# Feed-forward block: RMSNorm row factor moved from the token scaling to after the first matmul, with ReLU on VectorE and squaring on ScalarE

A Trainium2 kernel in raw Bass, reviewed for correctness before it was run.

## The reference

~~~python
import jax, jax.numpy as jnp
from jax import lax
import numpy as np
D_MODEL = 1024
BATCH = 1
SEQ = 512
DEPTH = 1
HEAD_DIM = 64
SB_HEADS = 8
SA_HEADS = 8
SA_KV_HEADS = 2
IDX_HEADS = 8
IDX_DIM = 32
TOPK_MAX = 256
Q_BLOCK = 128
D_FF = 4 * D_MODEL
EPS = 1e-6
SB_W = SB_HEADS * HEAD_DIM
SA_QW = SA_HEADS * HEAD_DIM
SA_KVW = SA_KV_HEADS * HEAD_DIM
IDX_QW = IDX_HEADS * IDX_DIM
SPLIT_SIZES = (SB_W, SB_W, SB_W, SA_QW, SA_KVW, SA_KVW, IDX_QW, IDX_DIM, IDX_HEADS, D_MODEL, D_MODEL)
PROJ_W = SB_W * 3 + SA_QW + 2 * SA_KVW + IDX_QW + IDX_DIM + IDX_HEADS + 2 * D_MODEL
kernel_name = "hybrid_stickbreak_dsa_gated_block"
def _rmsnorm(x, g):
    xf = x.astype(jnp.float32)
    xf = xf * lax.rsqrt(jnp.mean(xf * xf, axis=-1, keepdims=True) + EPS)
    return (xf * g.astype(jnp.float32)).astype(x.dtype)
def _split_cols(p):
    offs = np.cumsum(SPLIT_SIZES)[:-1].tolist()
    return jnp.split(p, offs, axis=-1)
def _stick_breaking(q, k, v):
    B, S, H, D = q.shape
    nblk = S // Q_BLOCK
    scale = D ** -0.5
    key_pos = jnp.arange(S)
    def block(i):
        qb = lax.dynamic_slice_in_dim(q, i * Q_BLOCK, Q_BLOCK, axis=1)
        z = jnp.einsum('bthd,bshd->bhts', qb, k,
                       preferred_element_type=jnp.float32) * scale
        qpos = i * Q_BLOCK + jnp.arange(Q_BLOCK)
        causal = key_pos[None, :] < qpos[:, None]
        log_beta = jax.nn.log_sigmoid(z)
        log_1mb = jnp.where(causal, jax.nn.log_sigmoid(-z), 0.0)
        later = lax.cumsum(log_1mb, axis=3, reverse=True) - log_1mb
        attn = jnp.where(causal, jnp.exp(log_beta + later), 0.0)
        return jnp.einsum('bhts,bshd->bthd', attn.astype(v.dtype), v)
    out = lax.map(block, jnp.arange(nblk))
    return out.transpose(1, 0, 2, 3, 4).reshape(B, S, H * D)
def _gather_rows(a, idx):
    return jax.vmap(lambda ab, ib: ab[ib])(a, idx)
def _dsa_attention(q, k, v, q_idx, k_idx, w_idx, slopes, top_k):
    B, S, Hq, D = q.shape
    Hkv = k.shape[2]
    G = Hq // Hkv
    Hi, Di = q_idx.shape[2], q_idx.shape[3]
    nblk = S // Q_BLOCK
    key_pos = jnp.arange(S)
    slopes_g = slopes.reshape(Hkv, G)
    def block(i):
        start = i * Q_BLOCK
        qpos = start + jnp.arange(Q_BLOCK)
        qb = lax.dynamic_slice_in_dim(q, start, Q_BLOCK, axis=1)
        qib = lax.dynamic_slice_in_dim(q_idx, start, Q_BLOCK, axis=1)
        wb = lax.dynamic_slice_in_dim(w_idx, start, Q_BLOCK, axis=1)
        rel = jnp.einsum('bthd,bsd->bths', qib, k_idx,
                         preferred_element_type=jnp.float32) * (Di ** -0.5)
        score = jnp.einsum('bth,bths->bts', wb.astype(jnp.float32), jax.nn.relu(rel))
        score = jnp.where(key_pos[None, None, :] <= qpos[None, :, None], score, -jnp.inf)
        _, idx = lax.top_k(score, top_k)
        valid = idx <= qpos[None, :, None]
        k_sel = _gather_rows(k, idx)
        v_sel = _gather_rows(v, idx)
        qg = qb.reshape(B, Q_BLOCK, Hkv, G, D)
        s = jnp.einsum('btgrd,btkgd->btgrk', qg, k_sel,
                       preferred_element_type=jnp.float32) * (D ** -0.5)
        dist = (qpos[None, :, None] - idx).astype(jnp.float32)
        s = s - slopes_g[None, None, :, :, None] * dist[:, :, None, None, :]
        s = jnp.where(valid[:, :, None, None, :], s, -jnp.inf)
        p = jax.nn.softmax(s, axis=-1)
        o = jnp.einsum('btgrk,btkgd->btgrd', p.astype(v.dtype), v_sel)
        return o.reshape(B, Q_BLOCK, Hq * D)
    out = lax.map(block, jnp.arange(nblk))
    return out.transpose(1, 0, 2, 3).reshape(B, S, Hq * D)
def setup_inputs(seed: int = 0) -> dict:
    key = jax.random.key(seed)
    ks = jax.random.split(key, 16)
    L = DEPTH
    def nrm(k, shape, fan_in):
        return jax.random.normal(k, shape, jnp.float32) * (fan_in ** -0.5)
    def gain(k, shape):
        return 1.0 + 0.02 * jax.random.normal(k, shape, jnp.float32)
    return {
        "x": jax.random.normal(ks[0], (BATCH, SEQ, D_MODEL), jnp.float32),
        "norm_mix": gain(ks[1], (L, D_MODEL)),
        "w_in": nrm(ks[2], (L, D_MODEL, PROJ_W), D_MODEL),
        "q_norm_sb": gain(ks[3], (L, HEAD_DIM)),
        "k_norm_sb": gain(ks[4], (L, HEAD_DIM)),
        "q_norm_sa": gain(ks[5], (L, HEAD_DIM)),
        "k_norm_sa": gain(ks[6], (L, HEAD_DIM)),
        "w_branch_sb": nrm(ks[7], (L, SB_W, D_MODEL), SB_W),
        "w_branch_sa": nrm(ks[8], (L, SA_QW, D_MODEL), SA_QW),
        "w_out": nrm(ks[9], (L, D_MODEL, D_MODEL), D_MODEL),
        "norm_mlp": gain(ks[10], (L, D_MODEL)),
        "w_ff1": nrm(ks[11], (L, D_MODEL, D_FF), D_MODEL),
        "w_ff2": nrm(ks[12], (L, D_FF, D_MODEL), D_FF),
    }
def reference(x, norm_mix, w_in, q_norm_sb, k_norm_sb, q_norm_sa, k_norm_sa,
              w_branch_sb, w_branch_sa, w_out, norm_mlp, w_ff1, w_ff2):
    B, S, _ = x.shape
    top_k = min(TOPK_MAX, S // 4)
    slopes = jnp.exp2(-8.0 * jnp.arange(1, SA_HEADS + 1, dtype=jnp.float32) / SA_HEADS)
    for l in range(DEPTH):
        h = _rmsnorm(x, norm_mix[l])
        proj = h @ w_in[l]
        (q_sb, k_sb, v_sb, q_sa, k_sa, v_sa,
         q_ix, k_ix, w_ix, g_sb, g_sa) = _split_cols(proj)
        q_sb = _rmsnorm(q_sb.reshape(B, S, SB_HEADS, HEAD_DIM), q_norm_sb[l])
        k_sb = _rmsnorm(k_sb.reshape(B, S, SB_HEADS, HEAD_DIM), k_norm_sb[l])
        v_sb = v_sb.reshape(B, S, SB_HEADS, HEAD_DIM)
        o_sb = _stick_breaking(q_sb, k_sb, v_sb)
        q_sa = _rmsnorm(q_sa.reshape(B, S, SA_HEADS, HEAD_DIM), q_norm_sa[l])
        k_sa = _rmsnorm(k_sa.reshape(B, S, SA_KV_HEADS, HEAD_DIM), k_norm_sa[l])
        v_sa = v_sa.reshape(B, S, SA_KV_HEADS, HEAD_DIM)
        q_ix = q_ix.reshape(B, S, IDX_HEADS, IDX_DIM)
        w_ix = w_ix * (IDX_HEADS ** -0.5)
        o_sa = _dsa_attention(q_sa, k_sa, v_sa, q_ix, k_ix, w_ix, slopes, top_k)
        merged = (jax.nn.sigmoid(g_sb) * (o_sb @ w_branch_sb[l])
                  + jax.nn.sigmoid(g_sa) * (o_sa @ w_branch_sa[l]))
        x = x + merged @ w_out[l]
        h2 = _rmsnorm(x, norm_mlp[l])
        x = x + jnp.square(jax.nn.relu(h2 @ w_ff1[l])) @ w_ff2[l]
    return x
_drawn_inputs = setup_inputs
def setup_inputs(seed=0):
    import zlib
    import numpy as np
    out = dict(_drawn_inputs(seed))
    spreads = {}
    factors = {'q_norm_sb': 8.0, 'k_norm_sb': 8.0, 'q_norm_sa': 8.0, 'k_norm_sa': 8.0, 'norm_mlp': 3.367}
    for name, (base, spread) in spreads.items():
        noise = np.random.default_rng([zlib.crc32(name.encode()), seed]).standard_normal(out[name].shape)
        drawn = base * np.exp(spread * noise) if base else spread * noise
        out[name] = __import__('jax').numpy.asarray(drawn.astype(out[name].dtype))
    for name, factor in factors.items():
        out[name] = (out[name] * factor).astype(out[name].dtype)
    return out
~~~

## The kernel before

This version passed the check below.

Parts that the change does not touch are left out, as marked.

~~~python
from contextlib import ExitStack
import concourse.bass as bass
from concourse import mybir
ALU = mybir.AluOpType
ACT = mybir.ActivationFunctionType
AX = mybir.AxisListType
F32 = mybir.dt.float32
F32R = mybir.dt.float32r
I32 = mybir.dt.int32
BF16 = mybir.dt.bfloat16
P = 128
S = 512
D = 1024
FF = 4 * D
TB = S // P
KD = D // P
HD = 64
SBH = 8
SAH, SAKV = 8, 2
GQ = SAH // SAKV
IXH, IXD = 8, 32
TOPK = min(256, S // 4)
EPS = 1e-6
MASKED = -1e30
TAKEN = -3e38
C_QSB, C_KSB, C_VSB, C_QSA, C_KVI = 0, 512, 1024, 1536, 2048
C_KW = 2560
C_GATE = 2600
RAW, CUT, SLAB = 4, 2, 2048
GROUPS = [C_KVI, C_QSB, C_KSB, C_QSA, C_VSB]
KVI, QSB, KSB, QSA, VSB = range(5)
SL_PROJ = 0
SL_GATE = SL_PROJ + 2 * len(GROUPS)
SL_BR = SL_GATE + 8
SL_OUT = SL_BR + 4
SL_FF = SL_OUT + 4
FG = 8
A11, S2, A12, S1, S4, S3, A22 = range(7)
HI = [A11, A12, S1, S2, S3, S4, A22]
LAST_BANK = [0, 1, 4, 5, 6, 7, 2, 3]
ZCOL = [0, 512, 1024, 896]
ZW = 1280
WARM = (2, 7)
def block_kernel(nc, x, norm_mix, w_in, q_norm_sb, k_norm_sb, q_norm_sa, k_norm_sa,
                 w_branch_sb, w_branch_sa, w_out, norm_mlp, w_ff1, w_ff2, out):
    ctx = ExitStack()
    with ctx:
        def sb(name, shape, dt, where=ctx):
            return where.enter_context(nc.sbuf_tensor(name, shape, dt))
        def sem(name):
            return ctx.enter_context(nc.semaphore(name))
# ... lines 52 to 116 left out
        SQ = 8
# ... lines 118 to 120 left out
        h11, h21, h12, h22 = (t[:, :, a:a + 256] for t in (hid_e, hid_o) for a in (0, 256))
        sums = qo_sb[:, 4:8, :].rearrange("p q (j t) -> p q j t", j=2)
        sum_of = {S1: sums[:, 0], S2: sums[:, 1], S3: sums[:, 2], S4: sums[:, 3]}
        left = {A11: h11, A12: h12, A22: h22, **sum_of}
        left_hi, left_lo = (t[:, 0:7, :].rearrange("p q (j t) -> p q j t", j=2) for t in (a_hi, a_lo))
        raw_f, raw_w = [raw[:, (SL_FF + j) % RAW, :] for j in (0, 1)], [raw[:, (SL_FF + j) % RAW, :] for j in (2, 3)]
        b11, b12, b21, b22 = (r.rearrange("p (j n c) -> p n j c", j=2, n=2)[:, n] for r in raw_w for n in (0, 1))
        def pair(t):
            return t.rearrange("p (j c) -> p j c", j=2)
        t1, t2 = (pair(qT_sa[:, 2 * j:2 * j + 2, :].rearrange("p a b -> p (a b)")) for j in (0, 1))
        t3, t4 = pair(slot(10, 2)), t2
        right = {A11: b11, S2: t2, A12: b21, S1: t1, S4: b22, S3: t3, A22: t4}
        zsum = [slot(8), slot(9)]
        home3 = [(pair(cut3_hi[:, a:a + 1024]), pair(cut3_lo[:, a:a + 1024])) for a in (0, 1024)] + [
            (pair(home_hi[:, :]), pair(home_lo[:, :]))]
        home4 = [(pair(cut_hi[:, s, a:a + 1024]), pair(cut_lo[:, s, a:a + 1024])) for s in range(2) for a in (0, 1024)]
        home = [home3[j] for j in (1, 2, 0, 1, 2, 0, 2)]
        last_right = [b11, b21, b12, b22]
        home_last = [home4[0], home4[1], home3[1], home3[0]]
        tok = [slot(0), slot(1)]
        kw_sb = slot(6)
        lg_flat = lg[:, :, :].rearrange("p a b -> p (a b)")
        q_parts = [t[:, 0:2 * S].rearrange("p (a b) -> p a b", a=2) for t in (sp_hi, sp_lo)]
        k_parts = [slot(3).bitcast(F32R), slot(4).bitcast(F32R)]
        q_in, k_in = gates[:, 8:16, :], slot(5)
# ... lines 146 to 152 left out
        MOFF = [0, 128, 384, 768]
# ... lines 154 to 159 left out
        ps = ctx.enter_context(nc.psum_tensor("ps", [P, 8 * S], F32))
# ... lines 161 to 180 left out
        ident_done = sem("ident_done")
        const_made = sem("const_made")
        const_cut = sem("const_cut")
        dist_done = sem("dist_done")
        mask0 = sem("mask0")
        gain_t = sem("gain_t")
        gain_ready = sem("gain_ready")
        kw_hi_done = sem("kw_hi_done")
        kw_cut = sem("kw_cut")
        row_sq = sem("row_sq")
        row_ready = sem("row_ready")
        row_scaled = sem("row_scaled")
        nt_done = sem("nt_done")
        nt_hi = sem("nt_hi")
        nt_cut = sem("nt_cut")
        proj_done = sem("proj_done")
        sq_done = sem("sq_done")
        ss_done = sem("ss_done")
        hr_done = sem("hr_done")
        proj_out = sem("proj_out")
        tr_done = sem("tr_done")
        tr_out = sem("tr_out")
        kix_done = sem("kix_done")
        kix_out = sem("kix_out")
        qix_hi = sem("qix_hi")
# ... lines 206 to 324 left out
        def stationary_weights(i, k, nk, col, dst, rhs_hi, rhs_lo, start, stop):
# ... lines 326 to 329 left out
            return nc.tensor.matmul(dst, w_lo, rhs_hi, start=False, stop=stop)
        def moving_weights(i, k, dst, l_hi, l_lo, start, stop):
            w_hi, w_lo = cut_slot(i, cut_hi, k, 4), cut_slot(i, cut_lo, k, 4)
            nc.tensor.matmul(dst, l_hi, w_hi, start=start, stop=False)
# ... lines 334 to 340 left out
        def _(sp):
# ... lines 342 to 378 left out
            for m in range(TB):
                sp.wait_ge(mg_cut, 4 * (m // 2) + 4)
                if m == 2:
                    sp.dma_start(mlp_gain, norm_mlp.to_broadcast([P, D])).then_inc(mlp_gain_in, 16)
                sp.dma_start(xres[:, m, :], x_d[m * P:(m + 1) * P, :]).then_inc(x2_in[m], 16)
            def load_f(n, half):
                j = (SL_FF + half) % RAW
# ... lines 386 to 402 left out
            load_f(1, 1)
            def load_round(g, f0=True, rest=True):
                if f0:
                    sp.wait_ge(f_lo, 2 * g + 3)
# ... lines 407 to 419 left out
            for u in range(8):
                n, m = divmod(u, TB)
                sp.wait_ge(x_final, u + 1)
                sp.dma_start(out[0, m * P:(m + 1) * P, n * 512:(n + 1) * 512],
                             xres[:, m, n * 512:(n + 1) * 512]).then_inc(y_out, 16)
            sp.wait_ge(y_out, 16 * 8)
        @block.gpsimd
        def _(pool):
# ... lines 428 to 452 left out
            for g in range(4):
# ... lines 454 to 467 left out
                if g == QSB:
                    link(pool.iota(dist_i, pattern=[[-1, S]], base=S - P, channel_multiplier=1))
                    pool.tensor_copy(dist[:, :], dist_i).then_inc(dist_done, 1)
                    link(pool.memset(topmask[0], 0.0))
                    pool.affine_select(out=topmask[0], in_=topmask[0], compare_op=ALU.is_ge, fill=MASKED, base=0,
# ... lines 473 to 475 left out
            for n in range(32):
# ... lines 477 to 485 left out
                else:
                    pool.wait_ge(bias_done, n)
                    pool.tensor_scalar(bias, sa_bias[(n - 1) % 4][:, 0:w], 2.0 ** (sa_head(n - 1) - sa_head(n)), None,
                                       ALU.mult).then_inc(bias_done, 1)
            for f in range(8):
                pool.wait_ge(br_out, 8 * (f // 4) + 4 + f % 4 + 1)
# ... lines 492 to 494 left out
            def left_low(g, q):
                pool.wait_ge(l_hi, 7 * g + HI.index(q) + 1)
                return pool.tensor_tensor(left_lo[:, q], left[q], left_hi[:, q].bitcast(F32), ALU.subtract).then_inc(l_lo, 1)
            def left_parts(g, first=False):
                if not first:
                    pool.wait_ge(l_lo, 7 * g)
                    pool.wait_ge(s_made, 4 * g)
                pool.wait_ge(f1_sq, 4 * g + 4)
                pool.tensor_tensor(sum_of[S1], h21, h22, ALU.add).then_inc(s_made, 1)
                left_low(g, A11)
                pool.wait_ge(s_made, 4 * g + 1)
                pool.tensor_tensor(sum_of[S2], sum_of[S1], h11, ALU.subtract).then_inc(s_made, 1)
                left_low(g, S2)
                pool.tensor_tensor(sum_of[S3], h11, h21, ALU.subtract).then_inc(s_made, 1)
                pool.wait_ge(s_made, 4 * g + 2)
                pool.tensor_tensor(sum_of[S4], h12, sum_of[S2], ALU.subtract).then_inc(s_made, 1)
                for q in (A12, S1, S4, S3, A22):
                    left_low(g, q)
# ... lines 513 to 515 left out
            for c in range(4):
                pool.wait_ge(hid_hi, c + 1)
                pool.tensor_tensor(left_lo[:, c], pair(hid[:, c, :]), left_hi[:, c].bitcast(F32), ALU.subtract).then_inc(hid_lo, 1)
        @block.scalar
        def _(act):
            A = nc.scalar.activation
            def norm_square(m, src, junk):
                A(junk, src, ACT.Square, accum_out=row_ss[:, m:m + 1]).then_inc(row_sq, 1)
            def norm_hi(u, dst):
                m, hf = divmod(u % 8, 2)
                act.wait_ge(nt_done, u + 1)
                A(dst[:, 4 * hf:4 * hf + 4, m * P:(m + 1) * P],
                  bank(4 + u % 2).rearrange("p (a b) -> p a b", a=4), ACT.Copy).then_inc(nt_hi, 1)
            def act_half(i):
                act.wait_ge(half_in[i], 16)
                A(cut_slot(i, cut_hi, 0, 2), raw[:, i, 0:SLAB // 2], ACT.Copy).then_inc(half_hi, 1)
            nc.scalar.preload_act_table_set("natural_log_exp_and_others")
            for m in range(TB):
# ... lines 534 to 552 left out
            act.wait_ge(gain_t, 1)
            A(gain[:, :], bank(7, 0, 4), ACT.Copy).then_inc(gain_ready, 1)
            act.wait_ge(gain_ready, 1)
            for j in (0, 2):
                A(gain[:, j:j + 1], gain[:, j:j + 1], ACT.Copy, scale=HD ** -0.5).then_inc(gain_ready, 1)
            act.wait_ge(kw_in, 16)
            A(kw_hi, kw_raw, ACT.Copy).then_inc(kw_hi_done, 1)
            def square(n):
                g, m = divmod(n, TB)
                act.wait_ge(proj_done, n + 1)
                if n >= 1:
                    act.wait_ge(ss_done, n)
                w = P if g == KVI else S
                A(slot(2)[:, 0:w], bank(m, 0, w), ACT.Square).then_inc(sq_done, 1)
            def turned(n):
                g, m = divmod(n, TB)
                act.wait_ge(tr_done, n + 1)
                b, t = 4 + n % 2, slice(m * P, (m + 1) * P)
                if g == KVI:
                    A(k_sa[:, t], bank(b, 0, P), ACT.Copy, scale=gain[:, 3:4])
                    A(q_parts[0][:, :, t], bank(b, P, 3 * P).rearrange("p (a b) -> p a b", a=2),
                      ACT.Copy).then_inc(qix_hi, 1)
                else:
                    dst, gj = {QSB: (q_sb, 0), KSB: (kT_sb, 1), QSA: (qT_sa, 2)}[g]
                    A(dst[:, :, t], bank(b).rearrange("p (a b) -> p a b", a=4), ACT.Copy,
                      scale=gain[:, gj:gj + 1]).then_inc(tr_out, 1)
            def index_start():
                act.wait_ge(wT_done, 1)
                A(w_tok[:, :, :], bank(7, 0, TB * IXH).rearrange("p (a b) -> p a b", a=TB), ACT.Copy,
                  scale=IXH ** -0.5).then_inc(w_ready, 1)
                act.wait_ge(ix_stacked, 20 * 16)
                A(q_stack[:, 0:4, :], q_in[:, 0:4, :], ACT.Copy).then_inc(ix_ready, 1)
            def index_relus(part):
                for u in range(4 * part, 4 * part + 4):
                    w = (u // 8 + 2) * P
                    act.wait_ge(rel_done, u + 1)
                    if u >= 2:
                        act.wait_ge(score_done, u - 1)
                    A(rel[u % 2][:, 0:w], bank(6 + u % 2, 0, w), ACT.Relu, scale=IXD ** -0.5).then_inc(relu_done, 1)
            for g in range(5):
                if g == KVI:
# ... lines 594 to 616 left out
            def decay(h):
# ... lines 618 to 622 left out
                act.wait_ge(act_self, 2 * h + 1)
                A(buf, buf, ACT.Exp, scale=-1.0).then_inc(act_self, 1)
            def log_of_decay(h):
                buf = lg[:, h % 2, :]
                act.wait_ge(act_self, 2 * h + 2)
                A(buf, buf, ACT.Ln, bias=1.0).then_inc(ln_done, 1)
            def gate_out(f):
                act.wait_ge(gate_done, f + 1)
                A(gates[:, f, :], bank(7), ACT.Exp, scale=-1.0).then_inc(gate_exp, 1)
            glns = [0]
            def gate_sigmoid(f):
# ... lines 634 to 636 left out
                act.wait_ge(gate_ln, glns[0])
                A(gates[:, f, :], gates[:, f, :], ACT.Exp, scale=-1.0).then_inc(gsb_ready if f < 8 else gsa_ready, 1)
            for c in range(SBH // 2):
                if c:
# ... lines 641 to 652 left out
            for n in range(32 + 2):
# ... lines 654 to 658 left out
                if n >= 2:
# ... lines 660 to 666 left out
                    A(pT[u % 2][:, q % 2, 0:b + 1, q % 4 // 2, :],
                      bank(2 + q % 2, 0, (b + 1) * P).rearrange("p (a b) -> p a b", b=P), ACT.Copy).then_inc(pt_out, 1)
                    if q % 4 == 3 and q < 31:
                        gate_out(8 + q // 4)
# ... lines 671 to 679 left out
            for c in range(8):
                if c == 4:
                    act.wait_ge(osa_out, 8)
                A(b_hi[:, c, :], (oT_sb if c < 4 else qT_sa)[:, c % 4, :], ACT.Copy).then_inc(o_hi, 1)
            gate_out(15)
            gate_sigmoid(15)
            act_cut(SL_BR + 1)
            for q in range(4):
                if q < 4:
                    act_cut(SL_BR + 2 + q)
                if q % 2:
                    for j in range(4):
                        f = 4 * (q // 2) + j
                        act.wait_ge(mg_sum, f + 1)
                        A(a_hi[:, f, :], gates[:, f, :], ACT.Copy).then_inc(mg_hi, 1)
            act_cut(SL_OUT + 2)
            act_cut(SL_OUT + 3)
            def f_high(n, half):
                act.wait_ge(*ff_arrived(half, n))
                A(ff_slab(n, half)[0], raw_f[half], ACT.Copy).then_inc(f_hi, 1)
            f_high(0, 0)
            for m in range(TB + 1):
                if m < TB:
                    act.wait_ge(wo_out, 4 + m + 1)
                    act.wait_ge(row_sq, TB + m)
                    norm_square(TB + m, xres[:, m, :], slot(14, 2))
                if m >= 1:
                    norm_hi(8 + 2 * (m - 1), b_hi)
                    norm_hi(9 + 2 * (m - 1), b_hi)
            def relu(n, c, first=False):
                act.wait_ge(f1_done, 4 * n + c + 1)
                if not first:
                    act.wait_ge(s_made, 4 * (n - 1) + (3 if c % 2 == 0 else 4))
                    act.wait_ge(l_lo, 7 * (n - 1) + (1 if c % 2 == 0 else 7))
                A(hid[:, c, :], bank(6 + c % 2), ACT.Relu).then_inc(f1_relu, 1)
            def left_high(n, q, first=False):
                if q in (A11, A12, A22):
                    act.wait_ge(f1_sq, 4 * n + 4)
                else:
                    act.wait_ge(s_made, 4 * n + q_made[q])
                if not first:
                    act.wait_ge(prod_done, prod_end(n - 1, q))
                A(left_hi[:, q], left[q], ACT.Copy).then_inc(l_hi, 1)
            q_made = {S1: 1, S2: 2, S3: 3, S4: 4}
            t_turn = {S1: 1, S3: 2, S2: 3, A22: 4}
            home_of = {A11: (-1, S1), S2: (-1, A22), A12: (-1, S3), S1: (0, A11), S4: (0, S2), S3: (0, A12), A22: (0, S4)}
            def right_high(g, q, first=False):
# ... lines 727 to 730 left out
                if first and q in (A11, A12):
                    act.wait_ge(f1_done, 2)
                elif not (first and q == S2):
                    back, user = home_of[q]
                    act.wait_ge(prod_done, prod_end(g + back, user))
                A(home[q][0], right[q], ACT.Copy).then_inc(r_hi, 1)
            def hidden_high(c):
                act.wait_ge(f1_sq, 4 * (FG - 1) + c + 1)
                act.wait_ge(prod_done, prod_end(FG - 2, c))
                A(left_hi[:, c], pair(hid[:, c, :]), ACT.Copy).then_inc(hid_hi, 1)
            def last_high(u):
                act.wait_ge(*ff_arrived(2 + u % 2, FG - 1))
                if u < 2:
                    act.wait_ge(f1_done, 4 * (FG - 1) + 2)
                else:
                    act.wait_ge(prod_done, prod_end(FG - 2, (S1, S3)[u - 2]))
                A(home_last[u][0], last_right[u], ACT.Copy).then_inc(last_hi, 1)
            act.wait_ge(wo_done, 8)
            f_high(0, 1)
            relu(0, 0, first=True)
            relu(0, 1, first=True)
            f_high(1, 0)
            relu(0, 2, first=True)
            right_high(0, A11, first=True)
            relu(0, 3, first=True)
            left_high(0, A11, first=True)
            def act_round(g, first=False, final=False):
                right_high(g, S2, first)
                for q in (A12, S1, S2):
                    left_high(g, q, first)
                right_high(g, A12, first)
                act.wait_ge(f1_done, 4 * g + 4)
                f_high(g + 1, 1)
                relu(g + 1, 0)
                for q in (S3, S4, A22):
                    left_high(g, q, first)
                right_high(g, S1)
                right_high(g, S4)
                if final:
                    hidden_high(0)
                relu(g + 1, 1)
            def act_round_end(g):
                act.wait_ge(f1_done, 4 * (g + 1) + 2)
                f_high(g + 2, 0)
                right_high(g, S3)
                relu(g + 1, 2)
                right_high(g, A22)
                right_high(g + 1, A11)
                relu(g + 1, 3)
                left_high(g + 1, A11)
            def act_last_end(g):
                last_high(0)
                hidden_high(1)
                right_high(g, S3)
                relu(g + 1, 2)
                last_high(1)
                last_high(2)
                hidden_high(2)
                right_high(g, A22)
                last_high(3)
                relu(g + 1, 3)
                hidden_high(3)
            act_round(0, first=True)
            act_round_end(0)
            with act.Fori(1, FG - 2) as g:
                act_round(g)
                act_round_end(g)
            act_round(FG - 2, final=True)
            act_last_end(FG - 2)
        @block.vector
        def _(dve):
            count = [0]
            def link(ins):
# ... lines 804 to 806 left out
            V = nc.vector
# ... lines 808 to 812 left out
            V.tensor_copy(mask_b, mask_f).then_inc(const_cut, 1)
            def norm_scale(m, dst, src, g):
                dve.wait_ge(row_ready, m + 1)
                V.scalar_tensor_tensor(out=dst, in0=src, scalar=row_r[:, m:m + 1], in1=g,
                                       op0=ALU.mult, op1=ALU.mult).then_inc(row_scaled, 1)
            def norm_lo(u, hi, lo):
                m, hf = divmod(u % 8, 2)
# ... lines 820 to 845 left out
            def topk_steps():
                for b in range(1, TB):
                    dve.wait_ge(causal_done, b)
                    for r in range(TOPK // 8):
# ... lines 850 to 852 left out
                        yield
                    V.tensor_scalar(topmask[b], topmask[b], TAKEN * 0.5, MASKED, ALU.is_gt, ALU.mult).then_inc(mask_ready, 1)
                    yield
            steps = topk_steps()
# ... lines 857 to 867 left out
            def head_scaled(n):
# ... lines 869 to 877 left out
                if g == QSA:
                    V.tensor_tensor(tok[n % 2].rearrange("p (r g d) -> p g r d", g=2, d=HD),
                                    bank(m).rearrange("p (g r d) -> p g r d", g=2, d=HD),
                                    r.rearrange("p (g r) -> p g r", g=2).unsqueeze(3).to_broadcast([P, 2, 4, HD]),
                                    ALU.mult).then_inc(proj_out, 1)
                else:
                    V.tensor_tensor(tok[n % 2][:, 0:nh * HD].rearrange("p (h d) -> p h d", d=HD),
                                    bank(m, 0, nh * HD).rearrange("p (h d) -> p h d", d=HD),
                                    r.unsqueeze(2).to_broadcast([P, nh, HD]), ALU.mult).then_inc(proj_out, 1)
            def index_scores(part):
                for u in range(4 * part, 4 * part + 4):
# ... lines 889 to 891 left out
                    if h == 0:
                        V.tensor_scalar(topmask[b], src, wgt, None, ALU.mult).then_inc(score_done, 1)
                    else:
                        dve.wait_ge(score_done, u)
                        V.scalar_tensor_tensor(out=topmask[b], in0=src, scalar=wgt, in1=topmask[b],
                                               op0=ALU.mult, op1=ALU.add).then_inc(score_done, 1)
            for g in range(5):
                if g == KVI:
# ... lines 900 to 994 left out
            for n in range(2, 32 + 2):
# ... lines 996 to 1002 left out
                link(V.reciprocal(rcp_l[:, j:j + 1], sum_p[:, j:j + 1]))
                V.tensor_scalar(sa_s[j][:, 0:w], sa_s[j][:, 0:w], rcp_l[:, j:j + 1], None, ALU.mult).then_inc(pn_done, 1)
                topk(0 if n < 8 else 1 if n < 20 else 60)
                if n % 8 in (5, 6) and n < 32:
# ... lines 1007 to 1015 left out
            for q in range(4):
                dve_cut(SL_BR + 2 + q)
                dve.wait_ge(*((gsb_ready, 8) if q % 2 == 0 else (gsa_ready, 4 * (q // 2) + 4)))
                for j in range(4):
                    f = 8 * (q % 2) + 4 * (q // 2) + j
                    dve.wait_ge(br_done, 4 * q + j + 1)
                    V.tensor_tensor(gates[:, f, :], bank(4 * (q % 2) + j), gates[:, f, :], ALU.mult).then_inc(br_out, 1)
                if q % 2:
                    for j in range(4):
# ... lines 1025 to 1036 left out
            dve_cut(SL_OUT + 3)
            def f_low(n, half):
                dve.wait_ge(f_hi, 2 * n + half + 1)
                hi, lo = ff_slab(n, half)
                V.tensor_tensor(lo, raw_f[half], hi.bitcast(F32), ALU.subtract).then_inc(f_lo, 1)
            f_low(0, 0)
            for m in range(TB + 1):
                if m < TB:
                    dve.wait_ge(wo_done, 4 + m + 1)
                    add_to_x(1, m).then_inc(wo_out, 1)
                    if m == 0:
                        dve.wait_ge(mlp_gain_in, 16)
                    norm_scale(TB + m, xn2[m % 2], xres[:, m, :], mlp_gain)
                if m >= 1:
                    norm_lo(2 * (TB + m) - 2, b_hi, b_lo)
                    norm_lo(2 * (TB + m) - 1, b_hi, b_lo)
            def square(n, c):
                dve.wait_ge(f1_relu, 4 * n + c + 1)
                V.scalar_tensor_tensor(out=hid[:, c, :], in0=bank(6 + c % 2), scalar=0.0, in1=hid[:, c, :],
                                       op0=ALU.max, op1=ALU.mult).then_inc(f1_sq, 1)
            def right_low(g, q):
                dve.wait_ge(r_hi, 7 * g + q + 1)
                hi, lo = home[q]
                V.tensor_tensor(lo, right[q], hi.bitcast(F32), ALU.subtract).then_inc(r_lo, 1)
            def t1_t3(g, first=False):
                if not first:
                    dve.wait_ge(r_lo, 7 * (g - 1) + 6)
                    dve.wait_ge(t_made, 4 * (g - 1) + 4)
                dve.wait_ge(*ff_arrived(2, g))
                V.tensor_tensor(t1, b12, b11, ALU.subtract).then_inc(t_made, 1)
                dve.wait_ge(*ff_arrived(3, g))
                V.tensor_tensor(t3, b22, b12, ALU.subtract).then_inc(t_made, 1)
# ... lines 1069 to 1077 left out
            BANK = {A11: 0, A12: 0, S2: 2, S3: 2, A22: 2, S1: 4, S4: 4}
            PART = {A12: (0, 0), S1: (2, 1), S4: (0, 1), S3: (2, 1), A22: (2, 0)}
            WROTE = {A11: (-1, S2), S2: (0, A11), A12: (-1, A12), S1: (-1, S3), S4: (-1, S4), S3: (0, S1), A22: (-1, A22)}
# ... lines 1081 to 1093 left out
                            add = V.tensor_tensor(zsum[t], src, zsum[t], ALU.add)
                    else:
                        m, n = PART[q]
                        part = xres[:, m + t, n * 512:(n + 1) * 512]
                        add = V.tensor_tensor(part, src, part, ALU.add)
                    add.then_inc(drained, 1)
            def add_z(m, n, drains):
                for t in range(2):
                    dve.wait_ge(drained, drains + t + 1)
                    part = xres[:, m + t, n * 512:(n + 1) * 512]
                    V.tensor_tensor(part, part, zsum[t], ALU.add).then_inc(z_added, 1)
            f_low(0, 1)
            square(0, 0)
            square(0, 1)
            t1_t3(0, first=True)
            t2_made(0, first=True)
            f_low(1, 0)
            square(0, 2)
            right_low(0, A11)
            square(0, 3)
            def dve_round(g, first=False):
                right_low(g, S2)
                right_low(g, A12)
                square(g + 1, 0)
                drain(g, A11, first)
                drain(g, S2, first)
                right_low(g, S1)
                t4_made(g)
                f_low(g + 1, 1)
                right_low(g, S4)
                square(g + 1, 1)
                drain(g, A12, first)
                right_low(g, S3)
                drain(g, S1, first)
            def dve_round_end(g, first=False):
                f_low(g + 2, 0)
                t1_t3(g + 1)
                square(g + 1, 2)
                drain(g, S4, first)
                right_low(g, A22)
                drain(g, S3, first)
                t2_made(g + 1)
                right_low(g + 1, A11)
                square(g + 1, 3)
                drain(g, A22, first)
            def last_low(u):
                dve.wait_ge(last_hi, u + 1)
                hi, lo = home_last[u]
                V.tensor_tensor(lo, last_right[u], hi.bitcast(F32), ALU.subtract).then_inc(last_lo, 1)
            def dve_last_end(g):
                last_low(0)
                square(g + 1, 2)
                last_low(1)
                drain(g, S4)
                last_low(2)
                right_low(g, A22)
                drain(g, S3)
                add_z(0, 1, 14 * g + 2 * S4)
                last_low(3)
                add_z(2, 1, 14 * g + 2 * S3)
                add_z(2, 0, 14 * g + 2 * S3)
                square(g + 1, 3)
                drain(g, A22, last=True)
                for u in range(8):
                    n, m = divmod(u, TB)
                    part = xres[:, m, n * 512:(n + 1) * 512]
                    dve.wait_ge(last_done, u + 1)
                    dve.wait_ge(drained, 14 * g + 14)
                    dve.wait_ge(z_added, 6)
                    V.tensor_tensor(part, bank(LAST_BANK[u]), part, ALU.add).then_inc(x_final, 1)
            dve.wait_ge(wo_out, 8)
            dve_round(0, first=True)
            dve_round_end(0, first=True)
            with dve.Fori(1, FG - 2) as g:
# ... lines 1168 to 1172 left out
        def _(pe):
            T = nc.tensor
            def norm_turn(m, src):
                pe.wait_ge(row_scaled, m + 1)
                for hf in range(2):
                    u = 2 * m + hf
                    if u >= 2:
                        pe.wait_ge(nt_cut, u - 1)
                    for k in range(4):
                        t = T.transpose(bank(4 + u % 2, k * P, (k + 1) * P),
                                        src[:, (4 * hf + k) * P:(4 * hf + k + 1) * P], ident[:, :])
                    t.then_inc(nt_done, 1)
            def keep_warm(n):
                for _ in range(n):
# ... lines 1187 to 1195 left out
            def slab_ready(i):
                pe.wait_ge(lo_done, i + 1)
            def project_part(g, half, m, between=None, first=False):
                for k in range(4):
                    kk, t = 4 * half + k, slice(m * P, (m + 1) * P)
# ... lines 1201 to 1238 left out
            project_part(KVI, 0, 0, first=True)
            project_part(KVI, 1, 0, first=True).then_inc(proj_done, 1)
            for m in range(1, TB):
                pe.wait_ge(nt_cut, 2 * m + 2)
# ... lines 1243 to 1248 left out
                if m == 2:
                    pe.wait_ge(gains_in, 64)
                    T.transpose(bank(7, 0, 4), gain_rows[:, :], ident[0:4, 0:4]).then_inc(gain_t, 1)
            pe.wait_ge(kw_cut, 1)
            for k in range(KD):
# ... lines 1254 to 1262 left out
            def index_logits(u):
# ... lines 1264 to 1266 left out
                T.matmul(bank(6 + u % 2, 0, (b + 1) * P), q_stack[:, h, b * P:(b + 1) * P],
                         k_stack[:, 0:(b + 1) * P], start=True, stop=True).then_inc(rel_done, 1)
            for g in range(1, 5):
                if g == KSB:
                    index_weights()
                project(g, 0, g == KSB)
                project(g, 1, g == KSB)
            def zt(h, i, t0=None):
                t0 = i if t0 is None else t0
                a = 3 * (h % 2) * S + ZCOL[i]
# ... lines 1277 to 1324 left out
            def sa_scores(pair):
# ... lines 1326 to 1328 left out
                for g in range(SAKV):
                    p = slice(64 * g, 64 * g + 64)
                    T.matmul(bank(g, 0, (b + 1) * P), qT_sa[p, r, b * P:(b + 1) * P],
                             k_sa[p, 0:(b + 1) * P], start=True, stop=True).then_inc(s_done, 1)
            pe.wait_ge(const_cut, 1)
            pe.wait_ge(tr_out, 16)
# ... lines 1335 to 1427 left out
            def ff1_part(n, c, a, b):
                w_hi, w_lo = ff_slab(n, c // 2)
                dst = bank(6 + c % 2, a, b)
                for k in range(KD):
                    w = slice(256 * k + (c % 2) * P, 256 * k + (c % 2) * P + P)
                    T.matmul(dst, w_hi[:, w], b_hi[:, k, a:b], start=(k == 0), stop=False)
                    T.matmul(dst, w_hi[:, w], b_lo[:, k, a:b], start=False, stop=False)
                    mm = T.matmul(dst, w_lo[:, w], b_hi[:, k, a:b], start=False, stop=(k == KD - 1))
                return mm
            def ff1(n, c, a=0):
                if c % 2 == 0:
                    pe.wait_ge(f_lo, 2 * n + c // 2 + 1)
                pe.wait_ge(f1_sq, 4 * n + c - 1)
                ff1_part(n, c, a, S).then_inc(f1_done, 1)
            BANK = {A11: 0, A12: 0, S2: 2, S3: 2, A22: 2, S1: 4, S4: 4}
            BEFORE = {A11: (-1, A12), S2: (-1, A22), S1: (-1, S4), A12: (0, A11), S4: (0, S1), S3: (0, S2), A22: (0, S3)}
            def product(g, q, first=False):
                hi, lo = home[q]
                pe.wait_ge(r_lo, 7 * g + q + 1)
                pe.wait_ge(l_lo, 7 * g + q + 1)
                opens = q in (A11, S2, S1, S3)
                back, before = BEFORE[q]
                for t in range(2):
                    if not (first and back):
                        pe.wait_ge(drained, 14 * (g + back) + 2 * before + t + 1)
                    for j in range(2):
                        l_h, l_l = (part[:, q, j, t * P:(t + 1) * P] for part in (left_hi, left_lo))
                        dst = bank(BANK[q] + t)
                        T.matmul(dst, l_h, hi[:, j, :], start=opens and j == 0, stop=False, skip_group_check=True)
                        T.matmul(dst, l_h, lo[:, j, :], start=False, stop=False, skip_group_check=True)
                        mm = T.matmul(dst, l_l, hi[:, j, :], start=False, stop=(j == 1), skip_group_check=True)
                    mm.then_inc(prod_done, 1)
            pe.wait_ge(f_lo, 1)
            pe.wait_ge(nt_cut, 12)
            ff1_part(0, 0, 0, 256)
            norm_turn(TB + 3, xn2[1])
            ff1_part(0, 1, 0, 256)
            pe.wait_ge(nt_cut, 16)
            ff1_part(0, 0, 256, S).then_inc(f1_done, 1)
            ff1_part(0, 1, 256, S).then_inc(f1_done, 1)
            ff1(0, 2)
            ff1(0, 3)
            pe.wait_ge(wo_out, 8)
            def pe_round(g, first=False):
                ff1(g + 1, 0)
                product(g, A11, first)
                product(g, S2, first)
                ff1(g + 1, 1)
                product(g, A12, first)
                product(g, S1, first)
                ff1(g + 1, 2)
                product(g, S4, first)
                product(g, S3, first)
                ff1(g + 1, 3)
                product(g, A22, first)
            pe_round(0, first=True)
            with pe.Fori(1, FG - 1) as g:
                pe_round(g)
            held = 14 * (FG - 2)
            for u in range(8):
                n, m = divmod(u, TB)
                dst = bank(LAST_BANK[u])
                if u in (4, 5):
                    pe.wait_ge(f1_sq, 4 * (FG - 1) + u - 1)
                else:
                    pe.wait_ge(drained, held + 2 * {0: A12, 2: A22, 4: S4}[LAST_BANK[u] // 2 * 2] + u % 2 + 1)
                for c in range(4):
                    if u == 0:
                        pe.wait_ge(hid_lo, c + 1)
                    if c < 2:
                        pe.wait_ge(last_lo, 2 * n + c + 1)
                    l_h, l_l = (part[:, c, m // 2, m % 2 * P:m % 2 * P + P] for part in (left_hi, left_lo))
                    hi, lo = (w[:, c // 2, :] for w in home_last[2 * n + c % 2])
                    T.matmul(dst, l_h, hi, start=(c == 0), stop=False)
                    T.matmul(dst, l_h, lo, start=False, stop=False)
                    mm = T.matmul(dst, l_l, hi, start=False, stop=(c == 3))
                mm.then_inc(last_done, 1)
_INS = ["x", "norm_mix", "w_in", "q_norm_sb", "k_norm_sb", "q_norm_sa", "k_norm_sa",
        "w_branch_sb", "w_branch_sa", "w_out", "norm_mlp", "w_ff1", "w_ff2"]
_OUTS = [((1, S, D), "float32")]
def kernel(**inputs):
# ... lines 1509 to 1514 left out
    for name in _INS:
        a = _np.ascontiguousarray(inputs[name])
        arrays[f"in_{name}_dram"] = a
        args.append(nc.dram_tensor(f"in_{name}_dram", a.shape, _mybir.dt.from_np(a.dtype), kind="ExternalInput").ap())
    for i, (shape, dtype) in enumerate(_OUTS):
        dt = _mybir.dt.from_np(_np.dtype(dtype))
        args.append(nc.dram_tensor(f"out_{i}_dram", shape, dt, kind="ExternalOutput").ap())
# ... lines 1522 to 1526 left out
~~~

## The change

The MLP norm no longer has to wait for the row statistics before its tokens are transposed. VectorE writes `x * gain` straight into `xn2`, and the per-token factor is applied to the hidden layer instead. That factor is spread over all partitions by a matmul of `ones_f` with a diagonal matrix of `row_r`, then kept in `token_r`. VectorE now computes `max(z, 0) * token_r` from PSUM and ScalarE squares it in place, so the PE gets its ff1 bank back after the first of the two steps.

~~~diff
--- before.py
+++ after.py
@@ -129,8 +129,9 @@
             return t.rearrange("p (j c) -> p j c", j=2)
         t1, t2 = (pair(qT_sa[:, 2 * j:2 * j + 2, :].rearrange("p a b -> p (a b)")) for j in (0, 1))
         t3, t4 = pair(slot(10, 2)), t2
         right = {A11: b11, S2: t2, A12: b21, S1: t1, S4: b22, S3: t3, A22: t4}
+        token_diag, token_r = qT_sa[:, 0, :], dist
         zsum = [slot(8), slot(9)]
         home3 = [(pair(cut3_hi[:, a:a + 1024]), pair(cut3_lo[:, a:a + 1024])) for a in (0, 1024)] + [
             (pair(home_hi[:, :]), pair(home_lo[:, :]))]
         home4 = [(pair(cut_hi[:, s, a:a + 1024]), pair(cut_lo[:, s, a:a + 1024])) for s in range(2) for a in (0, 1024)]
@@ -189,8 +190,11 @@
         kw_cut = sem("kw_cut")
         row_sq = sem("row_sq")
         row_ready = sem("row_ready")
         row_scaled = sem("row_scaled")
+        diag_made = sem("diag_made")
+        token_r_done = sem("token_r_done")
+        token_r_out = sem("token_r_out")
         nt_done = sem("nt_done")
         nt_hi = sem("nt_hi")
         nt_cut = sem("nt_cut")
         proj_done = sem("proj_done")
@@ -705,14 +709,11 @@
                     norm_square(TB + m, xres[:, m, :], slot(14, 2))
                 if m >= 1:
                     norm_hi(8 + 2 * (m - 1), b_hi)
                     norm_hi(9 + 2 * (m - 1), b_hi)
-            def relu(n, c, first=False):
-                act.wait_ge(f1_done, 4 * n + c + 1)
-                if not first:
-                    act.wait_ge(s_made, 4 * (n - 1) + (3 if c % 2 == 0 else 4))
-                    act.wait_ge(l_lo, 7 * (n - 1) + (1 if c % 2 == 0 else 7))
-                A(hid[:, c, :], bank(6 + c % 2), ACT.Relu).then_inc(f1_relu, 1)
+            def hidden_square(n, c):
+                act.wait_ge(f1_relu, 4 * n + c + 1)
+                A(hid[:, c, :], hid[:, c, :], ACT.Square).then_inc(f1_sq, 1)
             def left_high(n, q, first=False):
                 if q in (A11, A12, A22):
                     act.wait_ge(f1_sq, 4 * n + 4)
                 else:
@@ -746,50 +747,52 @@
                     act.wait_ge(prod_done, prod_end(FG - 2, (S1, S3)[u - 2]))
                 A(home_last[u][0], last_right[u], ACT.Copy).then_inc(last_hi, 1)
             act.wait_ge(wo_done, 8)
             f_high(0, 1)
-            relu(0, 0, first=True)
-            relu(0, 1, first=True)
+            act.wait_ge(token_r_done, 1)
+            A(token_r[:, :], bank(4), ACT.Copy, scale=-1.0).then_inc(token_r_out, 1)
+            hidden_square(0, 0)
+            hidden_square(0, 1)
             f_high(1, 0)
-            relu(0, 2, first=True)
+            hidden_square(0, 2)
             right_high(0, A11, first=True)
-            relu(0, 3, first=True)
+            hidden_square(0, 3)
             left_high(0, A11, first=True)
             def act_round(g, first=False, final=False):
                 right_high(g, S2, first)
                 for q in (A12, S1, S2):
                     left_high(g, q, first)
                 right_high(g, A12, first)
                 act.wait_ge(f1_done, 4 * g + 4)
                 f_high(g + 1, 1)
-                relu(g + 1, 0)
+                hidden_square(g + 1, 0)
                 for q in (S3, S4, A22):
                     left_high(g, q, first)
                 right_high(g, S1)
                 right_high(g, S4)
                 if final:
                     hidden_high(0)
-                relu(g + 1, 1)
+                hidden_square(g + 1, 1)
             def act_round_end(g):
                 act.wait_ge(f1_done, 4 * (g + 1) + 2)
                 f_high(g + 2, 0)
                 right_high(g, S3)
-                relu(g + 1, 2)
+                hidden_square(g + 1, 2)
                 right_high(g, A22)
                 right_high(g + 1, A11)
-                relu(g + 1, 3)
+                hidden_square(g + 1, 3)
                 left_high(g + 1, A11)
             def act_last_end(g):
                 last_high(0)
                 hidden_high(1)
                 right_high(g, S3)
-                relu(g + 1, 2)
+                hidden_square(g + 1, 2)
                 last_high(1)
                 last_high(2)
                 hidden_high(2)
                 right_high(g, A22)
                 last_high(3)
-                relu(g + 1, 3)
+                hidden_square(g + 1, 3)
                 hidden_high(3)
             act_round(0, first=True)
             act_round_end(0)
             with act.Fori(1, FG - 2) as g:
@@ -1045,16 +1048,24 @@
                     dve.wait_ge(wo_done, 4 + m + 1)
                     add_to_x(1, m).then_inc(wo_out, 1)
                     if m == 0:
                         dve.wait_ge(mlp_gain_in, 16)
-                    norm_scale(TB + m, xn2[m % 2], xres[:, m, :], mlp_gain)
+                    if m >= 2:
+                        dve.wait_ge(nt_done, 2 * (TB + m) - 2)
+                    V.tensor_tensor(xn2[m % 2], xres[:, m, :], mlp_gain, ALU.mult).then_inc(row_scaled, 1)
                 if m >= 1:
                     norm_lo(2 * (TB + m) - 2, b_hi, b_lo)
                     norm_lo(2 * (TB + m) - 1, b_hi, b_lo)
-            def square(n, c):
-                dve.wait_ge(f1_relu, 4 * n + c + 1)
-                V.scalar_tensor_tensor(out=hid[:, c, :], in0=bank(6 + c % 2), scalar=0.0, in1=hid[:, c, :],
-                                       op0=ALU.max, op1=ALU.mult).then_inc(f1_sq, 1)
+                    dve.wait_ge(row_ready, TB + m)
+                    V.tensor_scalar(token_diag[:, (m - 1) * P:m * P], ident[:, :], row_r[:, TB + m - 1:TB + m], None,
+                                    ALU.mult).then_inc(diag_made, 1)
+            def relu(n, c, first=False):
+                dve.wait_ge(f1_done, 4 * n + c + 1)
+                if not first:
+                    dve.wait_ge(s_made, 4 * (n - 1) + (3 if c % 2 == 0 else 4))
+                    dve.wait_ge(l_lo, 7 * (n - 1) + (1 if c % 2 == 0 else 7))
+                V.scalar_tensor_tensor(out=hid[:, c, :], in0=bank(6 + c % 2), scalar=0.0, in1=token_r[:, :],
+                                       op0=ALU.max, op1=ALU.mult).then_inc(f1_relu, 1)
             def right_low(g, q):
                 dve.wait_ge(r_hi, 7 * g + q + 1)
                 hi, lo = home[q]
                 V.tensor_tensor(lo, right[q], hi.bitcast(F32), ALU.subtract).then_inc(r_lo, 1)
@@ -1102,48 +1113,49 @@
                     dve.wait_ge(drained, drains + t + 1)
                     part = xres[:, m + t, n * 512:(n + 1) * 512]
                     V.tensor_tensor(part, part, zsum[t], ALU.add).then_inc(z_added, 1)
             f_low(0, 1)
-            square(0, 0)
-            square(0, 1)
+            dve.wait_ge(token_r_out, 1)
+            relu(0, 0, first=True)
+            relu(0, 1, first=True)
             t1_t3(0, first=True)
             t2_made(0, first=True)
             f_low(1, 0)
-            square(0, 2)
+            relu(0, 2, first=True)
             right_low(0, A11)
-            square(0, 3)
+            relu(0, 3, first=True)
             def dve_round(g, first=False):
                 right_low(g, S2)
                 right_low(g, A12)
-                square(g + 1, 0)
+                relu(g + 1, 0)
                 drain(g, A11, first)
                 drain(g, S2, first)
                 right_low(g, S1)
                 t4_made(g)
                 f_low(g + 1, 1)
                 right_low(g, S4)
-                square(g + 1, 1)
+                relu(g + 1, 1)
                 drain(g, A12, first)
                 right_low(g, S3)
                 drain(g, S1, first)
             def dve_round_end(g, first=False):
                 f_low(g + 2, 0)
                 t1_t3(g + 1)
-                square(g + 1, 2)
+                relu(g + 1, 2)
                 drain(g, S4, first)
                 right_low(g, A22)
                 drain(g, S3, first)
                 t2_made(g + 1)
                 right_low(g + 1, A11)
-                square(g + 1, 3)
+                relu(g + 1, 3)
                 drain(g, A22, first)
             def last_low(u):
                 dve.wait_ge(last_hi, u + 1)
                 hi, lo = home_last[u]
                 V.tensor_tensor(lo, last_right[u], hi.bitcast(F32), ALU.subtract).then_inc(last_lo, 1)
             def dve_last_end(g):
                 last_low(0)
-                square(g + 1, 2)
+                relu(g + 1, 2)
                 last_low(1)
                 drain(g, S4)
                 last_low(2)
                 right_low(g, A22)
@@ -1151,9 +1163,9 @@
                 add_z(0, 1, 14 * g + 2 * S4)
                 last_low(3)
                 add_z(2, 1, 14 * g + 2 * S3)
                 add_z(2, 0, 14 * g + 2 * S3)
-                square(g + 1, 3)
+                relu(g + 1, 3)
                 drain(g, A22, last=True)
                 for u in range(8):
                     n, m = divmod(u, TB)
                     part = xres[:, m, n * 512:(n + 1) * 512]
@@ -1436,9 +1448,9 @@
                 return mm
             def ff1(n, c, a=0):
                 if c % 2 == 0:
                     pe.wait_ge(f_lo, 2 * n + c // 2 + 1)
-                pe.wait_ge(f1_sq, 4 * n + c - 1)
+                pe.wait_ge(f1_relu, 4 * n + c - 1)
                 ff1_part(n, c, a, S).then_inc(f1_done, 1)
             BANK = {A11: 0, A12: 0, S2: 2, S3: 2, A22: 2, S1: 4, S4: 4}
             BEFORE = {A11: (-1, A12), S2: (-1, A22), S1: (-1, S4), A12: (0, A11), S4: (0, S1), S3: (0, S2), A22: (0, S3)}
             def product(g, q, first=False):
@@ -1462,8 +1474,10 @@
             ff1_part(0, 0, 0, 256)
             norm_turn(TB + 3, xn2[1])
             ff1_part(0, 1, 0, 256)
             pe.wait_ge(nt_cut, 16)
+            pe.wait_ge(diag_made, TB)
+            T.matmul(bank(4), ones_f, token_diag, start=True, stop=True).then_inc(token_r_done, 1)
             ff1_part(0, 0, 256, S).then_inc(f1_done, 1)
             ff1_part(0, 1, 256, S).then_inc(f1_done, 1)
             ff1(0, 2)
             ff1(0, 3)
@@ -1479,17 +1493,18 @@
                 product(g, S4, first)
                 product(g, S3, first)
                 ff1(g + 1, 3)
                 product(g, A22, first)
+            pe.wait_ge(token_r_out, 1)
             pe_round(0, first=True)
             with pe.Fori(1, FG - 1) as g:
                 pe_round(g)
             held = 14 * (FG - 2)
             for u in range(8):
                 n, m = divmod(u, TB)
                 dst = bank(LAST_BANK[u])
                 if u in (4, 5):
-                    pe.wait_ge(f1_sq, 4 * (FG - 1) + u - 1)
+                    pe.wait_ge(f1_relu, 4 * (FG - 1) + u - 1)
                 else:
                     pe.wait_ge(drained, held + 2 * {0: A12, 2: A22, 4: S4}[LAST_BANK[u] // 2 * 2] + u % 2 + 1)
                 for c in range(4):
                     if u == 0:
~~~

## The check

The check is the build for the chip, then a run in the instruction-level simulator with its race detector on. The run must end, and the outputs must be finite and agree with the reference within bounds. The ways it can end:

A. it passes
B. a data race: two accesses to the same memory (SBUF, PSUM or DRAM) that nothing orders, a PSUM bank conflict among them
C. a semaphore race: a wait that different increments can meet, or an increment or clear that is not ordered with a wait and can change what the wait sees
D. deadlock or hang: instructions wait on each other for ever, whether the build finds the cycle, the simulator stops, or the run times out
E. NaN or inf turns up in an output or on the way
F. wrong values: finite, but they differ from the reference by more than the check allows
G. a read of memory that was never written or still holds another tile's data, or an access out of bounds
H. the build refuses the kernel: no space, an operand or instruction that the hardware rules do not allow, or a check of the builder such as low-precision accumulation
I. the chip stops the program with an error

## The review, before the run

**`xres` in the MLP norm loop (least trusted).** Each trip on VectorE runs `add_to_x(1, m).then_inc(wo_out, 1)`, which updates the second half of `xres[:, m, :]`. It then runs `V.tensor_tensor(xn2[m % 2], xres[:, m, :], mlp_gain, ALU.mult)`, which reads the whole row block.

Before the change, `norm_scale` stood between them with `dve.wait_ge(row_ready, m + 1)`. That wait also ordered the add. ScalarE waits for `wo_out >= 4 + m + 1` before `norm_square`, the row factor follows from that sum, and `row_ready` comes last. The change drops this wait because the product no longer needs `row_r`.

What remains, trip by trip:
- m = 0: `mlp_gain_in >= 16`, a DMA that says nothing about the add.
- m = 1: no wait at all.
- m = 2, 3: `nt_done >= 2 * (TB + m) - 2`, that is 10 and 12. These are the transposes of blocks m-2, issued independently of this trip's add.

No trip waits for `wo_out >= 5 + m`. The read and the write are on one engine, but program order is not enough. The Trainium skill, "VectorE: DVE Perf Modes", says that the pipeline drain does not make a same-engine read-after-write safe and that a semaphore is needed.

The kernel follows that rule elsewhere. `add_z` waits for VectorE's own `drained`, the final adds wait for `z_added`, and `link(V.reciprocal(...))` precedes the use of `rcp_l`. The new `row_ready` wait before `token_diag` comes after the product, so it does not help.

**`xn2` reuse.** `nt_done >= 2 * (TB + m) - 2` is the end of block TB+m-2's transposes. Safe.

**`token_diag` (`qT_sa[:, 0, :]`).** Its earlier contents are consumed before the branch matmuls, well ahead of `wo_done`. The four diagonal blocks use `row_r[:, TB + m - 1]` after `row_ready >= TB + m`, and PE waits for `diag_made >= 4`. `t1` overwrites the region only after VectorE's `token_r_out` wait, which follows PE's read through `token_r_done`. Safe.

**Bank 4.** The last norm transposes there are drained by `nt_cut >= 16` before the broadcast matmul. PE waits for `token_r_out` before `pe_round(0)`, whose S1 product is the next writer of bank 4. Safe.

**`token_r` (`dist`).** The bias work that reads `dist` ends before the output projection. VectorE reads `token_r` only after `token_r_out`. Safe on the visible code.

**`hid`.** VectorE's `relu` keeps the old guards on `s_made` and `l_lo` and writes after `f1_done`. ScalarE squares after `f1_relu >= 4n + c + 1`. Pool and `left_high` still wait for `f1_sq`. Safe.

**Banks 6 and 7.** ff1 chunk c needs chunk c-2 read out, which is `f1_relu >= 4n + c - 1`. The last matmuls wait for 31 and 32, the right counts.

**Deadlock.** In each round VectorE's `relu(g+1, c)` needs only ScalarE work placed before `hidden_square(g+1, c)`. For c = 0 that is `right_high` of S2 and A12 and `left_high` up to S2. For c = 1 it is `right_high` of S4 and `left_high` of A22. For c = 2 and 3 it is `right_high` of S3, then of A22 and the next A11. At the start, `f_high(0, 1)` precedes ScalarE's `token_r_done` wait. The last round is ordered the same way. No cycle found.

**Numerics.** The row factor is positive, so `relu(r z) = r relu(z)`. The `scale=-1.0` only affects the sign, which the square removes. The hi/lo split is relative, so unnormalised tokens cost nothing.

**Not shown.** The contents, dtype and lifetime of `ones_f` cannot be seen. If its space were reused, values would be wrong.

Chances: A 8%, B 82%, C 1%, D 2%, E 1%, F 3%, G 1%, H 2%, I 0%.
Forecast: B

## The result

The version failed with a data race.

~~~text
RaceCondition: Single-core race (core 0)
READ(gates) without proper synchronization with prior op WRITE(gates) which is DVE instruction #427, but this READ is only synchronized with DVE instructions through #425.
Prior Instruction I-2431 : DVE TensorTensor wait:S[wo_done]>=5 out=[dt.float32@gates_set+512:[[8192, 128], [1, 512]]] in=[dt.float32@ps_set:[[4096, 128], [1, 512]], dt.float32@gates_set+512:[[8192, 128], [1, 512]]] op=AluOpType.add  update:S[wo_out]++1
Current Instruction I-2433 : DVE TensorTensor wait:S[mlp_gain_in]>=16 out=[dt.float32@gates_set+4096:[[8192, 128], [1, 1024]]] in=[dt.float32@gates_set:[[8192, 128], [1, 1024]], dt.float32@gates_set+6144:[[8192, 128], [1, 1024]]] op=AluOpType.mult  update:S[row_scaled]++1
~~~

## The repair

A later version passed the same check. Against the failing version:

~~~diff
--- before.py
+++ after.py
@@ -1045,18 +1045,19 @@
             f_low(0, 0)
             for m in range(TB + 1):
                 if m < TB:
                     dve.wait_ge(wo_done, 4 + m + 1)
                     add_to_x(1, m).then_inc(wo_out, 1)
                     if m == 0:
                         dve.wait_ge(mlp_gain_in, 16)
                     if m >= 2:
                         dve.wait_ge(nt_done, 2 * (TB + m) - 2)
+                    dve.wait_ge(wo_out, TB + m + 1)
                     V.tensor_tensor(xn2[m % 2], xres[:, m, :], mlp_gain, ALU.mult).then_inc(row_scaled, 1)
                 if m >= 1:
                     norm_lo(2 * (TB + m) - 2, b_hi, b_lo)
                     norm_lo(2 * (TB + m) - 1, b_hi, b_lo)
                     dve.wait_ge(row_ready, TB + m)
                     V.tensor_scalar(token_diag[:, (m - 1) * P:m * P], ident[:, :], row_r[:, TB + m - 1:TB + m], None,
                                     ALU.mult).then_inc(diag_made, 1)
             def relu(n, c, first=False):
                 dve.wait_ge(f1_done, 4 * n + c + 1)
~~~

## Why

**The fault.** In the MLP norm loop on VectorE, three steps follow each other in trip m = 0:

- `add_to_x(1, m).then_inc(wo_out, 1)` adds a PSUM bank into the second half of `xres[:, 0, :]`.
- `dve.wait_ge(mlp_gain_in, 16)` waits for the DMA that loads the gain.
- `V.tensor_tensor(xn2[m % 2], xres[:, m, :], mlp_gain, ALU.mult)` reads all 1024 columns of `xres[:, 0, :]`.

No wait stands between the add and the multiply for the add's own completion. The multiply can therefore read columns whose write has not been proved finished. Both run on VectorE, but program order on one engine does not count as ordering here.

**How the message arises.** The prior instruction waits for `S[wo_done]>=5`, which is `4 + m + 1` with m = 0. It writes `gates_set+512` over 512 columns and increments `wo_out`. The current instruction waits for `S[mlp_gain_in]>=16`, a wait that only m = 0 has. It reads `gates_set` from offset 0 over 1024 columns, which is `xres[:, 0, :]`, and reads the gain at `+6144`.

The two ranges overlap in columns 512 to 1023. The add is VectorE instruction #427, and the read is synchronized only through #425. The DMA semaphore says nothing about #427. The reported tensor is called `gates` because `xres`, `xn2` and the gain lie in that storage. The lines that lay them out are left out, but the operand offsets show it.

**What the old version had.** `norm_scale` waited for `row_ready`, at `TB + m + 1` for these calls. ScalarE's `norm_square(TB + m, ...)` follows `act.wait_ge(wo_out, 4 + m + 1)`, and the row factor is derived from that sum of squares. So the wait for the factor also proved that the add had finished. The lines that raise `row_ready` are left out, so this chain is read from the shown ends. The new product does not use the row factor. Removing the wait for it also removed the only ordering of the add.

**Other trips.** At m = 1 there is no wait between add and multiply. At m = 2 and 3 the wait is for `nt_done` 10 and 12, transposes of an earlier block, which do not depend on this trip's add. The same fault is expected there. The run stopped at its first report, so this is not run.

**The repair.** It adds one line, `dve.wait_ge(wo_out, TB + m + 1)`, before the multiply. ScalarE's existing wait, `4 + m + 1`, uses the same number for the same add. `wo_out` is raised when the add completes, four earlier increments precede this loop (their lines are left out, but the shown waits for `4 + m + 1` and for 8 imply them), and this trip's add is number 5 + m. The count therefore cannot be met without the add the multiply reads.

That is a real cure: it orders the write before the read in every trip and does not merely quiet the report. It cannot deadlock on itself, because the increment comes from an earlier instruction of the same engine.

No other line differs. The diagonal matmul, `token_r`, the exchange of ReLU and square between engines, and the wait of ff1 on `f1_relu` stayed as they were and passed with this repair.

## On a chip

The Trainium skill, "VectorE: DVE Perf Modes", reports measured stale reads between two consecutive VectorE operations without a semaphore, so the ordering is really missing on the chip. Harm in this instance is not shown. The measured cases read a `[P, 1]` scalar operand or the tail just written, while this multiply reads 512 older columns before it reaches the columns the add wrote.

## The review in hindsight

The review was right in both letter and place. The deciding step was to ask what the deleted `row_ready` wait had protected besides `row_r`. It traced the chain through ScalarE's `wo_out` wait and then listed what each trip had left: "m = 0: `mlp_gain_in >= 16`, a DMA that says nothing about the add". The tool names exactly that pair of instructions.

It also tested the later `row_ready` wait before `token_diag` and saw that it comes after the product.

One small imprecision: it quotes the old wait as `dve.wait_ge(row_ready, m + 1)`, the helper's own text. The call passed `TB + m`, so the count in this loop was `TB + m + 1`. The conclusion does not depend on it.

The other places it closed as safe (`xn2`, `token_diag`, bank 4, `hid`, banks 6 and 7, the round order) are consistent with the repaired version passing after a single added wait.

## What to carry to other kernels

When a change removes a wait because its value is no longer used, list every earlier write that the wait ordered indirectly, through other engines as well as directly. Then look in each trip for a remaining wait that implies each of those writes. Two instructions on one VectorE queue still need a completion wait or an explicit drain between them when the second reads what the first wrote.
